# Two-layer trunk: HGRN and LRU mixers with Strassen feed-forward blocks

A Trainium2 kernel in Tile, and a series of changes to it. Each change is traced through the code, then its result is given.

The kernel runs an HGRN mixer, a feed-forward block, an LRU mixer and a second feed-forward block; normalisations are generator jobs that `tick` steps between matmuls. Operands are split into float32r hi and lo tiles, and `gemm` issues three matmuls per pair into a PSUM bank. `ffn` forms seven Strassen products from the `sops` operands held in `slab`, spills hidden tiles and sums to the DRAM tiles `hd` and `wd`, and then walks `seq`, four rounds of NJ entries, where `ahead` issues loads and `items` splits them. Tiles of one tag share its `bufs` slots, Tile derives the waits from the accesses, and `keep` holds chosen instructions in program order.

## The inputs

The reference program's inputs, by name, type and shape:

~~~text
x: float32 [1, 1024, 1024]
norm_mix: float32 [2, 1024]
norm_ffn: float32 [2, 1024]
norm_final: float32 [1024]
hgrn_w_in: float32 [1, 1024, 4096]
hgrn_lb: float32 [2, 1024]
hgrn_norm: float32 [1, 128]
hgrn_w_out: float32 [1, 1024, 1024]
lru_w_in: float32 [1, 1024, 2048]
lru_conv_w: float32 [1, 4, 1024]
lru_conv_b: float32 [1, 1024]
lru_wa: float32 [1, 4, 256, 256]
lru_ba: float32 [1, 1024]
lru_wx: float32 [1, 4, 256, 256]
lru_bx: float32 [1, 1024]
lru_lambda: float32 [1, 1024]
lru_w_out: float32 [1, 1024, 1024]
ffn_w_in: float32 [2, 1024, 5632]
ffn_w_out: float32 [2, 2816, 1024]
~~~

## The kernel

This version passes the check below. Parts that the changes do not touch are left out, as marked.

~~~python
import math
from contextlib import ExitStack
import concourse.bass as bass
import concourse.tile as tile
from concourse import mybir
from concourse.masks import make_identity
from concourse._compat import with_exitstack
F32 = mybir.dt.float32
F32R = mybir.dt.float32r
I32 = mybir.dt.int32
U8 = mybir.dt.uint8
AF = mybir.ActivationFunctionType
ALU = mybir.AluOpType
P = 128
H = 512
EPS = 1e-6
GELU_C = 0.7978845608028654
N_ST, N_OUT = 7000.0, 1500.0
BLO = "010"
DELAY = {
    "n10": (7000.0, 3000.0),
    "n11": (6400.0, 2500.0),
# ... lines 23 to 27 left out
TAILS = (1, 3)
GRP = 4
LASTO = ((0, 0), None, (1, 0), None, (0, 1), (1, 1))
G_PL = 5500.0
LATE = 1
LASTC = 2
N_F, N_G = 2000.0, 2000.0
XC = 8, 0
Q1, Q2, Q3, Q4 = 4000.0, 600.0, 9000.0, 4
W_AT = (4, 6)
AHEAD = 3
NBT = 1
BT = ("F", "slab")
WL = "01000"
G_LV, G_PK, G_PU, G_PO, LAG = 1300.0, 1000.0, 1500.0, 5500.0, 1000.0
# ... lines 43 to 66 left out
):
    nc = tc.nc
    _, S, D = x.shape
    KT = D // P
    NHALF = S // H
    CPH = H // P
    DFF = ffn_w_out.shape[1]
    NH = hgrn_w_in.shape[2] // (4 * P)
    NB = lru_wa.shape[1]
    cp = ctx.enter_context(tc.tile_pool(name="const", bufs=1))
    sp = ctx.enter_context(tc.tile_pool(name="work", bufs=2))
    ps = ctx.enter_context(tc.tile_pool(name="psum", bufs=8, space=bass.MemoryType.PSUM))
    dp = ctx.enter_context(tc.tile_pool(name="spill", bufs=1, space=bass.MemoryType.DRAM))
    keep = tc.keep_in_program_order
    fix = [True]
    def ordered(f):
        def g(*args, **kwargs):
            ins = f(*args, **kwargs)
            return keep(ins) if fix[0] else ins
        return g
    tt = ordered(nc.vector.tensor_tensor)
    ts = ordered(nc.vector.tensor_scalar)
    stt = ordered(nc.vector.scalar_tensor_tensor)
    vcopy = ordered(nc.vector.tensor_copy)
    act = ordered(nc.scalar.activation)
    dma = ordered(nc.sync.dma_start)
    mm = nc.tensor.matmul
    BUFS = {"slab": 57, "x": 16, "raw": 6, "whi": 6, "wlo": 6, "F": 1}
    def t2k(tag, name, dtype=F32):
        return sp.tile([P, H], dtype, tag=tag, name=name, bufs=BUFS.get(tag, 2))
    def slab(name, dtype=F32):
        return t2k("slab", name, dtype)
    def psb(name):
        return ps.tile([P, H], F32, tag="p", name=name, bufs=8)
    def pe(ins):
        return keep(ins)
    ident = cp.tile([P, P], F32, name="ident")
    make_identity(nc, ident[:])
    ones = cp.tile([P, P], F32, name="ones")
    nc.vector.memset(ones[:], 1.0)
    identi = cp.tile([P, P], U8, name="identi")
    nc.vector.tensor_copy(identi[:], ident[:])
    masks = {}
    def make_mask(m):
        mf = t2k("D", f"mf{m}")[:, :P]
        keep(nc.gpsimd.memset(mf, 0.0))
        v = mf.rearrange("p (b h m) -> p b h m", h=2, m=m)[:, :, 1, :]
        keep(nc.gpsimd.memset(v, 1.0))
        nb = P // (2 * m)
        keep(
            nc.gpsimd.affine_select(
                out=v, in_=v, pattern=[[-2 * m, nb], [0, m]], compare_op=ALU.is_ge, fill=0.0, base=0, channel_multiplier=1
            )
        )
        keep(
            nc.gpsimd.affine_select(
                out=v, in_=v, pattern=[[2 * m, nb], [0, m]], compare_op=ALU.is_ge, fill=0.0, base=m - 1, channel_multiplier=-1
            )
        )
        mi = cp.tile([P, P], U8, name=f"mask{m}")
        keep(nc.gpsimd.tensor_copy(mi[:], mf))
        masks[m] = mi
    xT = {}
    xd = {(d, half): dp.tile([P, H], F32, name=f"xd{d}_{half}") for half in range(NHALF) for d in range(KT)}
    def half_of(d, half):
        if (d, half) not in xT:
            xT[d, half] = t2k("x", f"xT{d}_{half}")
        return xT[d, half][:]
    def put_away(d, half):
        nc.sync.dma_start(xd[d, half][:], half_of(d, half))
        del xT[d, half]
    def bring_back(ds, half):
        for d in ds:
            keep(nc.sync.dma_start(half_of(d, half), xd[d, half][:]))
    xr, sq0 = {}, {}
    def load_x(half, d):
        xr[half, d] = slab(f"xr{half}_{d}")
        dma(
            xr[half, d][:].rearrange("p (c f) -> p c f", f=P),
            x[0, half * H : (half + 1) * H, d * P : (d + 1) * P].rearrange("(c p) f -> p c f", p=P),
        )
    def turn_x(half, d):
        pt = psb(f"ptx{half}_{d}")
        for i in range(CPH):
            pe(nc.tensor.transpose(pt[:, i * P : (i + 1) * P], xr[half, d][:, i * P : (i + 1) * P], ident[:]))
        return pt
    def square_x(half, d):
        sq = t2k("A" if d else "u", f"sqx{half}_{d}")
        act(sq[:], xr[half, d][:], AF.Square)
        if d:
            keep(nc.gpsimd.tensor_tensor(sq0[half][:], sq0[half][:], sq[:], ALU.add))
        else:
            sq0[half] = sq
    def factors_x(half):
        st = sp.tile([P, CPH], F32, tag="st0", name=f"st0_{half}")
        sq = sq0[half][:].rearrange("p (c f) -> p c f", f=P)
        keep(nc.vector.tensor_reduce(st[:], sq, mybir.AxisListType.X, ALU.add))
        rs = cp.tile([P, CPH], F32, name=f"rsx{half}")
        vcopy(rs[:], rsqrt(f"n0{half}", st[:], 1.0 / D, CPH))
        return rs[:]
    def split(name, src, tag="slab", lo_engine=None, kept=False):
        hi = t2k({"slab": "slab", "w": "whi"}[tag], f"hi_{name}", F32R)
        lo = t2k({"slab": "slab", "w": "wlo"}[tag], f"lo_{name}", F32R)
        act(hi[:], src, AF.Copy)
        ins = (lo_engine.tensor_tensor if lo_engine else tt)(lo[:], src, hi[:], ALU.subtract)
        if kept:
            keep(ins)
        return hi, lo
    def halves(name, src, lo_engine=None):
        hi, lo = slab(f"hi_{name}", F32R), slab(f"lo_{name}", F32R)
        act(hi[:], src, AF.Copy)
        sub = (lo_engine or nc.vector).tensor_tensor
        return (hi, lo), lambda: keep(sub(lo[:], src, hi[:], ALU.subtract))
    def load(name, src):
        raw = t2k("raw", f"raw_{name}")
        w = raw[:]
        if len(src.shape) == 3:
            w = w.rearrange("p (k f) -> p k f", k=src.shape[1])
        dma(w, src)
        return raw[:]
    def w_cols(name, w, c0, tag="w", lo_engine=None):
        src = w[:, c0 : c0 + P].rearrange("(k p) f -> p k f", p=P)
        raws = [load(f"{name}_{j}", src[:, 4 * j : 4 * j + 4, :]) for j in range(KT // 4)]
        res = []
        for j, raw in enumerate(raws):
            hi, lo = split(f"{name}_{j}", raw, tag, lo_engine)
            res += [(hi[:, k * P : (k + 1) * P], lo[:, k * P : (k + 1) * P]) for k in range(4)]
        return res
    def w_row(name, w, r, lo_engine=None, tag="w"):
        raws = [load(f"{name}_{j}", w[r : r + P, j * H : (j + 1) * H]) for j in range(D // H)]
        res = []
        for j, raw in enumerate(raws):
            hi, lo = split(f"{name}_{j}", raw, tag, lo_engine)
            res += [(hi[:, k * P : (k + 1) * P], lo[:, k * P : (k + 1) * P]) for k in range(4)]
        return res
    clock = [0.0]
    jobs, cores = [], []
    def step(c):
        try:
            c[1] = clock[0] + next(c[0])
        except StopIteration:
            (cores if c in cores else jobs).remove(c)
    def tick(ns):
        clock[0] += ns
        for c in jobs[:]:
            if c[1] <= clock[0]:
                step(c)
        for c in cores[:2]:
            if c[1] <= clock[0]:
                step(c)
    def start(gen):
        c = [gen, clock[0]]
        jobs.append(c)
        return c
    def finish(c):
        while c in jobs:
            step(c)
    def gemm(pt, ops, first=True, last=True, skip=False, ns=648):
        n = len(ops)
        for i, ((wh, wl), (xh, xl)) in enumerate(ops):
            st = (first and i == 0, last and i == n - 1)
            pe(mm(pt, wh, xh, start=st[0], stop=False, skip_group_check=skip))
            pe(mm(pt, wh, xl, start=False, stop=False, skip_group_check=skip))
            pe(mm(pt, wl, xh, start=False, stop=st[1], skip_group_check=skip))
            tick(ns)
    def rsqrt(name, src, scale, n):
        m = sp.tile([P, n], F32, tag="rs_m", name=f"rm_{name}")
        ts(m[:], src, scale, EPS, ALU.mult, ALU.add)
        yi = sp.tile([P, n], I32, tag="rs_i", name=f"ri_{name}")
        ts(yi[:], m[:].bitcast(I32), -0.5, 1597463007.0, ALU.mult, ALU.add)
        y = yi[:].bitcast(F32)
        for it in range(3):
            a = sp.tile([P, n], F32, tag="rs_a", name=f"ra_{name}_{it}")
            yn = sp.tile([P, n], F32, tag="rs_y", name=f"ry_{name}_{it}")
# ... lines 241 to 245 left out
    def norm_stats(name, half):
        acc = t2k("u", f"acc_{name}")
        act(acc[:], half_of(0, half), AF.Square)
        for d in range(1, KT):
            sq = t2k("A", f"sq_{name}_{d}")
            act(sq[:], half_of(d, half), AF.Square)
            tt(acc[:], acc[:], sq[:], ALU.add)
        yield DELAY[name][0]
        st = psb(f"st_{name}")
        for i in range(CPH):
            pe(mm(st[:, i : i + 1], acc[:, i * P : (i + 1) * P], ones[:, 0:1], start=True, stop=True))
        return rsqrt(name, st[:, :CPH], 1.0 / D, CPH)
    def row_scale(name, rs, n_bc):
        dg = sp.tile([P, CPH, P], F32, tag="slab", name=f"dg_{name}", bufs=BUFS["slab"])
# ... lines 260 to 271 left out
    def norm_half(name, wname, wi, half):
        nm = f"{name}{half}"
        rs = yield from norm_stats(nm, half)
        bc = yield from row_scale(nm, rs, DELAY[nm][1])
        hn[half] = []
        for d in range(KT):
            h = slab(f"hf_{nm}_{d}")
            stt(h[:], half_of(d, half), pc(wname, wi * KT + d), bc[:], ALU.mult, ALU.mult)
            hi, lo = split(f"hn_{nm}_{d}", h[:], lo_engine=nc.gpsimd if d % 2 else None)
            hn[half].append((hi[:], lo[:]))
            yield 0.0
    sops = {}
    def norm_strassen(name, wname, wi, half):
# ... lines 285 to 288 left out
        def normed(d):
            h = slab(f"hs_{nm}_{d}")
            ins = stt(h[:], half_of(d, half), pc(wname, wi * KT + d), bc[:], ALU.mult, ALU.mult)
            if half:
                keep(ins)
            put_away(d, half)
            return h
        if half == 0:
            sops["f"] = []
            for d in range(KT):
                h = normed(d)
                sops["f"].append(h)
                key = "11" if d < K2 else "21"
                sops.setdefault(key, []).append(split(f"b_{nm}_{d}", h[:], lo_engine=nc.gpsimd))
            return
        b11, b21 = sops["f"][:K2], sops["f"][K2:]
        pool = nc.gpsimd.tensor_tensor
        b12, t = [], []
        def part(key, j, src, on_pool=False):
            r, low = halves(f"{key}_{nm}_{j}", src[:], nc.gpsimd if on_pool else None)
            def end():
                low()
                sops.setdefault(key, []).append(r)
            return end
        def step_22(j):
            t.append(normed(K2 + j))
            return part("22", j, t[j])
        def step_12(j):
            b12.append(normed(j))
        def step_t3(j):
            keep(tt(t[j][:], t[j][:], b12[j][:], ALU.subtract))
            return part("t3", j, t[j])
        def step_t2(j):
            keep(tt(t[j][:], t[j][:], b11[j][:], ALU.add))
            return part("t2", j, t[j])
        low = None
# ... lines 325 to 337 left out
        for j in range(K2):
            pool(b11[j][:], b12[j][:], b11[j][:], ALU.subtract)
            pool(b21[j][:], t[j][:], b21[j][:], ALU.subtract)
        for key, v in (("t1", b11), ("t4", b21)):
            for j in range(K2):
                part(key, j, v[j], key == "t4")()
                yield 0.0
    def hn_ops(ws, half):
        return list(zip(ws, hn[half]))
    def add_x(d, half, po):
        xs = half_of(d, half)
        tt(xs, xs, po[:], ALU.add)
    rates = []
    def lower_bounds():
        lbm, lb0, lb1, omlb = small("lbm"), small("lb0"), small("lb1"), small("omlb")
        tt(lbm[:], pcs("lb", 0, KT), pcs("lb", KT, KT), ALU.max)
        tt(lb0[:], pcs("lb", 0, KT), lbm[:], ALU.subtract)
        tt(lb1[:], pcs("lb", KT, KT), lbm[:], ALU.subtract)
        act(lb0[:], lb0[:], AF.Exp)
        act(lb1[:], lb1[:], AF.Exp)
        tt(lb0[:], lb0[:], lb1[:], ALU.add)
        nc.vector.reciprocal(lb0[:], lb0[:])
        tt(omlb[:], lb1[:], lb0[:], ALU.mult)
        return omlb
    def hgrn(norms, after):
        w_in, w_out = hgrn_w_in[0], hgrn_w_out[0]
        KD = NH * P
        operand, side, second, factors, raws = norms
        ws0, omlb = [], []
        ats = [sp.tile([P, CPH, P], F32, tag="slab", name=f"at{i}", bufs=BUFS["slab"]) for i in range(2)]
        n_at = [0]
        state = {}
        def core(h, half, hd, qt, ft, kt, vt, sink, flags):
# ... lines 371 to 460 left out
            ss = sp.tile([P, CPH], F32, tag="ss", name=f"ss_{nm}")
# ... lines 462 to 482 left out
        def drain(n=0):
            while len(cores) > n:
                step(cores[0])
        def drain_tail(n=0):
            for c in cores[: max(len(cores) - n, 0)]:
                while c in cores and not c[2]["tail"]:
                    step(c)
        def value_split(hp, j, raw, lo_engine=None):
            hi, lo = split(f"v{hp}_{j}", raw, "w", lo_engine, bool(lo_engine))
            return [(hi[:, k * 2 * P : (k + 1) * 2 * P], lo[:, k * 2 * P : (k + 1) * 2 * P]) for k in range(2)]
        def value_weights(hp):
            raws = [value_load(hp, j) for j in range(KT // 2)]
            return [w for j, raw in enumerate(raws) for w in value_split(hp, j, raw)]
        def values_out(hp, half, c2, pv):
            vt = slab(f"vt_{hp}_{half}_{c2}")
            for cc in range(2):
                q = slice(cc * 2 * P, (cc + 1) * 2 * P)
                c = 2 * c2 + cc
                act(vt[:, q], pv[:, q], AF.Copy, scale=factors.get(factors.rs, half)[:, c : c + 1])
            return vt
# ... lines 503 to 525 left out
        def values(hp, half, wv):
            vt = []
            for c2 in range(CPH // 2):
                pv = psb(f"pv_{hp}_{half}_{c2}")
                for cc in range(2):
                    t = slice((2 * c2 + cc) * P, (2 * c2 + cc + 1) * P)
                    ops = [((xh[:, t], xl[:, t]), w) for (xh, xl), w in zip(hn[half], wv)]
                    gemm(pv[:, cc * 2 * P : (cc + 1) * 2 * P], ops, ns=327)
                if c2 == 0 and hp:
                    drain_tail(1 - half)
                vt.append(values_out(hp, half, c2, pv))
            return vt
        def unit(h, half, hd, ws, vt, sink):
            wf, wq, wg = ws
            nm = f"{h}_{half}"
            def projected(n, w, o):
                pt = psb(f"p{n}_{nm}")
                gemm(pt[:], hn_ops(w, half))
                tt(o[:], pt[:], factors.get(factors.bc, half)[:], ALU.mult)
            def silu(o, name):
                sg = t2k("A", f"sg_{name}")
                act(sg[:], o[:], AF.Sigmoid)
                tt(o[:], o[:], sg[:], ALU.mult)
                return o
# ... lines 550 to 563 left out
            def gate():
                gt = slab(f"g_{nm}")
                projected("g", wg, gt)
                if not late:
                    drain(1)
                flags["g"] = silu(gt, f"g{nm}")
# ... lines 570 to 575 left out
        def out_w(hp, j, tag="w"):
            res = []
            for h in (2 * hp, 2 * hp + 1):
                hi, lo = split(f"ho{h}_{j}", load(f"ho{h}_{j}", w_out[h * P : (h + 1) * P, j * H : (j + 1) * H]), tag, nc.gpsimd)
                res.append((hi, lo))
            return res
        def out_half(hps, j, wss, hf):
            G = H // P
# ... lines 584 to 596 left out
        def out_pair(hp, j, ws, halves=range(NHALF)):
            for hf in halves:
                out_half([hp], j, [ws], hf)
        sinks = []
        for h in range(NH):
# ... lines 602 to 622 left out
            if h == 0:
                while len(hn[1]) < KT:
                    step(factors.job)
                vts.append(values(hp, 1, wv))
            gates.append(unit(h, 1, hd, ws, vts[1], sink))
            for g in gates:
                if g:
                    g()
            if hd == 0 and 0 < h < NH - 2:
                for j in range(D // H):
                    out_pair(hp - 1, j, out_w(hp - 1, j))
# ... lines 634 to 663 left out
    def lru(norms, after):
        w_in, w_out = lru_w_in[0], lru_w_out[0]
        TB = lru_wa.shape[2] // P
        W = NB * TB * P
        tails, carry = {}, {}
        nhz, ncz = rates
        def conv_half(n, half, ws):
            res = []
            for i in range(TB):
# ... lines 673 to 683 left out
                if half + 1 < NHALF:
                    tails[c] = sp.tile([P, 3], F32, tag="tail", name=f"tail_{nm}")
# ... lines 686 to 688 left out
        def conv_w(n):
            return [w_cols(f"u{n * TB + i}", w_in, W + (n * TB + i) * P, "w", nc.gpsimd) for i in range(TB)]
        def gelu_w(c, tag="w"):
            return w_cols(f"y{c}", w_in, c * P, tag, nc.gpsimd)
        def gelu2(c, half, wy):
            nm = f"{c}_{half}"
            py = psb(f"py_{nm}")
            gemm(py[:], hn_ops(wy, half))
            y2 = slab(f"y2_{nm}")
            act(y2[:], py[:], AF.Square, scale=math.sqrt(0.044715))
            stt(y2[:], y2[:], 1.0, py[:], ALU.add, ALU.mult)
            act(y2[:], y2[:], AF.Tanh, scale=GELU_C)
            stt(y2[:], y2[:], 1.0, py[:], ALU.add, ALU.mult)
            return y2
        def recur(n, ucs, y2s, res, hold):
            wab = []
            for gname, w in (("a", lru_wa[0]), ("x", lru_wx[0])):
                raw = load(f"{gname}{n}", w[n].rearrange("(k p) f -> p k f", p=P))
                wab.append(split(f"{gname}{n}", raw, "w", nc.gpsimd))
            for half in range(NHALF):
                gates, ths = [], []
                for i in range(TB):
                    c = n * TB + i
                    nm = f"{c}_{half}"
                    for gi, bname in enumerate(("ba", "bx")):
                        pg = psb(f"pg{gi}_{nm}")
                        wh, wl = wab[gi]
                        cols = [slice((k * TB + i) * P, (k * TB + i + 1) * P) for k in range(TB)]
                        us = [ucs[half][k][1] for k in range(TB)]
                        gemm(
                            pg[:],
                            [((wh[:, q], wl[:, q]), (u[0][:], u[1][:])) for q, u in zip(cols, us)],
                        )
                        g = t2k("E" if gi else "B", f"gt{gi}_{nm}")
# ... lines 723 to 735 left out
                for i in range(TB):
# ... lines 737 to 740 left out
                    keep(act(th[:], th[:], AF.Sqrt))
                    nc.gpsimd.tensor_tensor(ig[:], ig[:], uc[:], ALU.mult)
                    tt(th[:], th[:], ig[:], ALU.mult)
                    hs = t2k("A", f"hs_{nm}")
# ... lines 745 to 747 left out
                    if half + 1 < NHALF:
                        carry[c] = sp.tile([P, 1], F32, tag="carry", name=f"carry_{nm}")
# ... lines 750 to 754 left out
        def mixed(n, i, half, y2s, res, hold):
            y2 = y2s[i, half]
            stt(y2[:], hold[i, half][:], 0.5, y2[:], ALU.mult, ALU.mult)
            res[i, half] = split(f"my{n * TB + i}_{half}", y2[:])
        def project(n, my, ws, halves=range(NHALF)):
            for d in range(KT):
                for hf in halves:
                    po = psb(f"po_l{n}_{d}_{hf}")
                    ms = [my[i, hf] for i in range(len(ws))]
                    gemm(po[:], [(w[d], (m[0][:], m[1][:])) for w, m in zip(ws, ms)])
                    add_x(d, hf, po)
        def project_w(n, tag="w"):
            return [w_row(f"lo{n}_{i}", w_out, (n * TB + i) * P, nc.gpsimd, tag) for i in range(TB)]
        finish(norms[0])
        prev = None
        for n in range(NB):
# ... lines 771 to 794 left out
            if n == NB - 1:
                wl = project_w(n, "slab")
                rec = recur(n, ucs, y2s, my, hold)
                for what in LASTO:
                    if not what:
                        next(rec, None)
                        continue
                    i, half = what
                    wys[i] = wys.get(i) or gelu_w(c0 + i)
                    y2s[what] = gelu2(c0 + i, half, wys[i])
                    if what in hold:
# ... lines 806 to 808 left out
            for half in recur(n, ucs, y2s, my, hold):
                for i in range(1, TB):
                    if (i, half) in y2s:
                        continue
                    wys[i] = wys.get(i) or gelu_w(c0 + i)
                    y2s[i, half] = gelu2(c0 + i, half, wys[i])
                    mixed(n, i, half, y2s, my, hold)
# ... lines 816 to 830 left out
    def ffn(l, norms, after):
        w_in, w_out = ffn_w_in[l], ffn_w_out[l]
        NF = DFF // P
        K2 = KT // 2
        add = nc.gpsimd.tensor_tensor
        spilled = lambda n: [dp.tile([P, H], F32, name=f"{n}d{l}_{j}") for j in range(NF // 2)]
        hd = {k: spilled(f"h{k}") for k in ("b11", "b21", "b22", "t1", "t2", "t3", "t4")}
        wd = {k: spilled(f"w{k}") for k in ("s1", "s2", "s3", "s4")}
        def products(pts, name, srcs, op, first=True, w_lo=None):
            ws = [split(f"{name}_{i}", src, "w", w_lo) for i, src in enumerate(srcs)]
            for k in range(K2):
                q = slice(k * P, (k + 1) * P)
                while len(sops.get(op, ())) <= k:
                    step(norms[1])
                for pt, (hi, lo) in zip(pts, ws):
                    xh, xl = sops[op][k]
                    gemm(pt[:], [((hi[:, q], lo[:, q]), (xh[:], xl[:]))], first and k == 0, True, True)
        def product(pt, name, src, op, first=True):
            products([pt], name, [src], op, first)
        def quarter(f, up, j):
            src = w_in[j * D // 2 : (j + 1) * D // 2, up * DFF + f * P : up * DFF + (f + 1) * P]
            return load(f"fi{l}_{f}_{up}_{j}", src.rearrange("(k p) f -> p k f", p=P))
        def begin(f, c11=None):
            nm = f"{l}_{f}"
            c11 = c11 or t2k("x", f"c11_{nm}")
            a11, a12 = quarter(f, 0, 0), quarter(f, 0, 1)
            pa, pb = psb(f"pa_{nm}"), psb(f"pb_{nm}")
            w_lo = nc.gpsimd if f < 3 and BLO[f] == "1" else None
            products([pa], f"a11_{nm}", [a11], "11", True, w_lo)
            products([pb], f"a12_{nm}", [a12], "21", True, w_lo)
            act(c11[:], pa[:], AF.Copy)
            tt(c11[:], c11[:], pb[:], ALU.add)
            act(c11[:], c11[:], AF.Silu)
            return a11, a12, pa, c11
        def sums(f, a11, a12):
            a21, a22 = quarter(f, 1, 0), quarter(f, 1, 1)
            s1, s2 = t2k("D", f"s1_{l}_{f}")[:], t2k("E", f"s2_{l}_{f}")[:]
            add(s1, a21, a22, ALU.add)
            add(s2, s1, a11, ALU.subtract)
            add(a12, a12, s2, ALU.subtract)
            add(a11, a11, a21, ALU.subtract)
            return s1, s2, a11, a12, a22
        hidden, later = {}, []
        def spill(where, t):
            nc.sync.dma_start(where[:], t)
        def store(f, half, t):
            key = f"b{f % 2 + 1}{2 - half}"
            hidden[f, half] = t
            if key != "b12":
                spill(hd[key][f // 2], t[:])
            if (f ^ 1, half ^ 1) in hidden and len([k for k in hidden if k[0] // 2 == f // 2]) == 4:
                later.append((x_sums, f // 2))
        def x_sums(j):
            b12, b11, b22, b21 = [hidden.pop((f, half))[:] for f in (2 * j, 2 * j + 1) for half in range(2)]
            add(b11, b12, b11, ALU.subtract)
            spill(hd["t1"][j], b11)
            add(b12, b22, b12, ALU.subtract)
            spill(hd["t3"][j], b12)
            add(b22, b22, b11, ALU.subtract)
            spill(hd["t2"][j], b22)
            add(b21, b21, b22, ALU.subtract)
            spill(hd["t4"][j], b21)
        def w_sums(j):
            a = {}
            for r in range(2):
                for c in range(2):
                    a[r, c] = t2k("x", f"da{l}_{j}_{r}{c}")
                    src = w_out[(2 * j + c) * P : (2 * j + c + 1) * P, r * H : (r + 1) * H]
                    nc.sync.dma_start(a[r, c][:], src)
            a11, a12, a21, a22 = [a[k][:] for k in ((0, 0), (0, 1), (1, 0), (1, 1))]
            add(a22, a21, a22, ALU.add)
            spill(wd["s1"][j], a22)
            add(a21, a11, a21, ALU.subtract)
            spill(wd["s3"][j], a21)
            add(a11, a22, a11, ALU.subtract)
            spill(wd["s2"][j], a11)
            add(a12, a12, a11, ALU.subtract)
            spill(wd["s4"][j], a12)
        def sums_due():
            while later:
                f, j = later.pop(0)
                f(j)
        def rest(f, a11, a12, pa, c11, then=None):
            nm = f"{l}_{f}"
            s1, s2, s3, s4, a22 = sums(f, a11, a12)
            if then:
                then()
            pc_, pd = psb(f"pc_{nm}"), psb(f"pd_{nm}")
            product(pa, f"s2_{nm}", s2, "t2", False)
            sums_due()
            u2 = t2k("x", f"u2_{nm}")
            act(u2[:], pa[:], AF.Copy)
            product(pc_, f"s1_{nm}", s1, "t1")
            product(pa, f"s3_{nm}", s3, "t3", False)
            u3 = t2k("u", f"u3_{nm}")
            act(u3[:], pa[:], AF.Copy)
            c22 = t2k("u", f"c22_{nm}")
            tt(c22[:], u3[:], pc_[:], ALU.add)
            product(pd, f"a22_{nm}", a22, "t4")
            tt(u3[:], u3[:], pd[:], ALU.subtract)
            tt(c11[:], c11[:], u3[:], ALU.mult)
            store(f, 0, c11)
            product(pc_, f"s4_{nm}", s4, "22", False)
            tt(u2[:], u2[:], pc_[:], ALU.add)
            act(u2[:], u2[:], AF.Silu)
            tt(u2[:], u2[:], c22[:], ALU.mult)
            store(f, 1, u2)
        def rest_pair(begun):
            F2 = range(len(begun))
            ss = [sums(f, *begun[f][:2]) for f in F2]
            banks = lambda n: [psb(f"{n}_{l}_{f}") for f in F2]
            col = lambda i: [t[i] for t in ss]
            p3, p7 = banks("p3"), banks("p7")
            products(p3, f"s4_{l}", col(3), "22", True, WLO[0])
            products(p7, f"s3_{l}", col(2), "t3", True, WLO[1])
            pas = [b[2] for b in begun]
            products(pas, f"s2_{l}", col(1), "t2", False, WLO[2])
            u2, u3 = [], []
            for f in F2:
                u2.append(t2k("x", f"u2_{l}_{f}"))
                u3.append(t2k("u", f"u3_{l}_{f}"))
                act(u2[f][:], pas[f][:], AF.Copy)
                tt(u3[f][:], u2[f][:], p7[f][:], ALU.add)
                tt(u2[f][:], u2[f][:], p3[f][:], ALU.add)
            p5, p4 = banks("p5"), banks("p4")
            products(p5, f"s1_{l}", col(0), "t1", True, WLO[3])
            for f in F2:
                tt(u2[f][:], u2[f][:], p5[f][:], ALU.add)
                act(u2[f][:], u2[f][:], AF.Silu)
                c22 = t2k("x", f"c22_{l}_{f}")
                tt(c22[:], u3[f][:], p5[f][:], ALU.add)
                tt(c22[:], c22[:], u2[f][:], ALU.mult)
                store(f, 1, c22)
            products(p4, f"a22_{l}", col(4), "t4", True, WLO[4])
            for f in F2:
                c11 = begun[f][3]
                tt(u3[f][:], u3[f][:], p4[f][:], ALU.subtract)
                tt(c11[:], c11[:], u3[f][:], ALU.mult)
                store(f, 0, c11)
        NJ, DG, TAIL = NF // 2, KT // 2, TAILS[l]
        sub, plus = ALU.subtract, ALU.add
        def fetch(name, src, tag="slab"):
            t = t2k(tag, f"ld_{name}")
            keep(nc.sync.dma_start(t[:], src))
            return t[:]
        def w_part(name, f, cols, tag="raw"):
            return fetch(name, w_out[f * P : (f + 1) * P, cols * H : (cols + 1) * H], tag)
        def pair(name, wsrc, xsrc, w_lo, tag):
            w = split(f"w{name}", wsrc, tag, w_lo)
            return w, split(f"x{name}", xsrc)
        def mul(pt, ops, first=False, tiles=range(DG), c=slice(0, H)):
            (wh, wl), (xh, xl) = ops
            for i in tiles:
                q = slice(i * P, (i + 1) * P)
                gemm(pt[i][:, c], [((wh[:, q], wl[:, q]), (xh[:, c], xl[:, c]))], first, True, True, c_ns(c))
        def c_ns(c):
            return 648.0 * (c.stop - c.start) / H
        def loads(r, j):
            nm = f"{l}_{r}_{j}"
            top, bot = 2 * j, 2 * j + 1
            if r == 0:
                tags = ("x", "x") if j < 2 else ("raw", "raw") if j < 3 else ("raw", "slab")
                a11, b11 = w_part(f"a11{nm}", top, 0, tags[0]), fetch(f"b11{nm}", hd["b11"][j][:], tags[1])
                return a11, b11, w_part(f"a12{nm}", bot, 0, tags[0]), fetch(f"b21{nm}", hd["b21"][j][:], tags[1])
            if r == 3:
                return w_part(f"a22{nm}", bot, 1), fetch(f"t4{nm}", hd["t4"][j][:])
            keys = (("s2", "t2"), ("s1", "t1")) if r == 1 else (("s3", "t3"), ("s4", "b22"))
            return [fetch(f"{k}{nm}", d[k][j][:], t) for ks in keys for k, d, t in zip(ks, (wd, hd), ("raw", "slab"))]
        def items(n, r, j, ld):
            nm = f"{l}_{r}_{j}"
            tag = "w" if r == 0 and j < 2 else "slab"
            first = pair(f"1{nm}", ld[0], ld[1], None if n < 4 else nc.gpsimd, tag)
            return first, pair(f"2{nm}", ld[2], ld[3], None, tag) if len(ld) > 2 else None
        def close_a(r):
            for i in range(DG):
                d, half = [(i, 1), (i, 0), (DG + i, 0), (DG + i, 1)][r]
                add_x(d, half, pa[i])
        def close_b(r):
            for i in range(DG):
                d, half = [(i, 1), (DG + i, 0), (i, 0)][r]
                add_x(d, half, pb[i])
        seq = [(r, j) for r in range(4) for j in range(NJ)]
        lds, its = {}, {}
        backs = {(0, 6): [(0, 1)], (1, 6): [(0, 0), (DG, 0)], (3, 4): [(DG, 1)]}
        def ahead(n, n_ld):
            if n in lds and n not in its:
                its[n] = items(n, *seq[n], lds[n])
            for m in range(n + 1, min(n + n_ld + 1, len(seq))):
                if m not in lds:
                    for d, half in backs.get(seq[m], ()):
                        bring_back(range(d, d + DG), half)
                    lds[m] = loads(*seq[m])
        WLO = [nc.gpsimd if c == "1" else None for c in WL]
        finish(norms[0])
        ex = [t2k(BT[i], f"c11_{l}_{2 + i}") for i in range(NBT)]
        begun = [begin(0), begin(1)] + [begin(2 + i, ex[i]) for i in range(NBT)]
        finish(norms[1])
        rest_pair(begun[:2])
        for f in range(2, 2 + NBT):
            rest(f, quarter(f, 0, 0), quarter(f, 0, 1), *begun[f][2:])
        made = []
        for f in range(2 + NBT, NF - 1):
            if f % 2 or f in (4, 8):
                later.append((w_sums, len(made)))
                made.append(f)
            rest(f, *begin(f))
        b0 = begin(NF - 1)
        for n in range(2):
            lds[n] = loads(*seq[n])
        rest(NF - 1, *b0, lambda: lds.update({2: loads(*seq[2])}))
        for n in range(2):
            its[n] = items(n, *seq[n], lds[n])
        sops.clear()
        pa, pb = [[psb(f"p{n}_{l}_{i}") for i in range(DG)] for n in "ab"]
        res = []
        late = None
        for n, (r, j) in enumerate(seq):
            ahead(n + 2, 3)
            if n == 5:
                sums_due()
            for m in (3, 4, 5) if r == 3 else ():
                ahead(n + m, 1)
            ia, ib = its[n]
            if n < len(seq) - TAIL:
                mul(pa, ia, n == 0)
            elif n == len(seq) - 1:
                NC = CPH // LASTC if l else CPH
                if l:
                    final_squares(1, range(DG), 0, CPH)
                for c0 in range(0, CPH, NC):
                    c = slice(c0 * P, (c0 + NC) * P)
                    for i in range(DG):
                        for m in range(TAIL):
                            mul(pa, its[n - TAIL + 1 + m][0], tiles=[i], c=c)
                        if l:
                            xs = half_of(DG + i, 1)[:, c]
                            tt(xs, xs, pa[i][:, c], ALU.add)
                    if l:
                        res.append(start(after(1, c0, NC, DG)))
            if late:
                rb, jb, ops = late
                mul(pb, ops, rb < 2 and jb == 0)
                if jb == NJ - 1:
                    close_b(rb)
                    if rb == 2:
                        res.append(start(after(0)))
            late = ib and (r, j, ib)
            if j == NJ - 1 and (l == 0 or r < 3):
                close_a(r)
        return res if l else res + [start(after(1))]
    accs = {}
    def final_squares(half, ds, c0, n):
        q = slice(c0 * P, (c0 + n) * P)
        if half not in accs:
            accs[half] = t2k("u", f"accf{half}")
        acc = accs[half][:, q]
# ... lines 1087 to 1097 left out
        for d in ds:
            xs = half_of(d, half)[:, q]
            act(xs, xs, AF.Copy, scale=pc("fin", d))
    def final(half, c0=0, n=CPH, first=0):
        nm = f"fin{half}_{c0}"
        final_squares(half, range(first, KT), c0, n)
        yield N_ST if half == 0 else N_F
        st = psb(f"st_{nm}")
# ... lines 1106 to 1113 left out
        for i in range(n):
            t0 = half * H + (c0 + i) * P
            for g in range(KT // 4):
# ... lines 1117 to 1120 left out
                ot = slab(f"ot{nm}_{i}_{g}")
                if g % 2 and (half == 0 or c0):
                    ts(ot[:], pt[:], rs[:, i : i + 1], None, ALU.mult)
                else:
# ... lines 1125 to 1128 left out
    phases = [
        (hgrn, lambda hf: norm_strassen("n1", "ffn", 0, hf)),
        (lambda n, ah: ffn(0, n, ah), lambda hf: norm_half("n2", "mix", 1, hf)),
        (lru, lambda hf: norm_strassen("n3", "ffn", 1, hf)),
        (lambda n, ah: ffn(1, n, ah), final),
    ]
    vecs = [
# ... lines 1136 to 1147 left out
    mix = cp.tile([P, 2 * KT], F32, name="mix")
    nrows = sum(v.shape[0] for _, v in vecs)
    prm = cp.tile([P, nrows], F32, name="prm")
    col = {"mix": 0}
    def load_rows():
        r0 = 0
        for name, v in vecs:
            dma(rows[r0 : r0 + v.shape[0], :], v)
            col[name] = r0
            r0 += v.shape[0]
    def turn_rows(o, src, n):
        pt = psb("prm_ps")
        pe(nc.tensor.transpose(pt[:, :n], src[:n, :], ident[:n, :n]))
        vcopy(o[:, :n], pt[:, :n])
    def pc(name, i):
        t = mix if name == "mix" else prm
        return t[:, col[name] + i : col[name] + i + 1]
    def pcs(name, i, n):
        return prm[:, col[name] + i : col[name] + i + n]
    def small(name, n=KT):
        return cp.tile([P, n], F32, name=name)
    def value_load(hp, j):
        src = hgrn_w_in[0][:, 2 * NH * P + hp * 2 * P : 2 * NH * P + (hp + 1) * 2 * P]
        return load(f"v{hp}_{j}", src.rearrange("(k p) f -> p k f", p=P)[:, 2 * j : 2 * j + 2, :])
    class factors:
        rs, bc, job = {}, {}, None
        @staticmethod
        def get(which, half):
            while half not in which:
                step(factors.job)
            return which[half]
    hn.update({0: [], 1: []})
    def operand(half, d):
        pt = turn_x(half, d)
        hi, lo = slab(f"hi_x{half}_{d}", F32R), slab(f"lo_x{half}_{d}", F32R)
        act(hi[:], pt[:], AF.Copy, scale=pc("mix", d))
        stt(lo[:], pt[:], pc("mix", d), hi[:], ALU.mult, ALU.subtract)
        if d % 8 < XC[half]:
            vcopy(half_of(d, half), pt[:])
        else:
            act(half_of(d, half), pt[:], AF.Copy)
        hn[half].append((hi[:], lo[:]))
    def scales(half, n_bc):
        factors.rs[half] = factors_x(half)
        bc = yield from row_scale(f"n0{half}", factors.rs[half], n_bc)
        factors.bc[half] = slab(f"bc0_{half}")
        act(factors.bc[half][:], bc[:], AF.Copy)
    first_scales = scales(0, 0.0)
    def side(k):
        if k < 4:
            square_x(0, 2 * k)
            square_x(0, 2 * k + 1)
        else:
            square_x(1, 2 * k - 8)
            square_x(1, 2 * k - 7)
        if k == 5:
            next(first_scales)
    def second():
        yield Q1
        next(first_scales, None)
        turn_rows(prm, rows, nrows)
        for d in range(KT):
            operand(1, d)
            yield Q2
            if d == Q4:
                last = scales(1, 0.0)
                next(last)
        yield Q3
        next(last, None)
# ... lines 1217 to 1231 left out
_INS = [
# ... lines 1233 to 1236 left out
_OUTS = [((1, 1024, 1024), "float32")]
def kernel(**inputs):
# ... lines 1239 to 1245 left out
    for name in _INS:
        a = _np.ascontiguousarray(inputs[name])
        arrays[f"in_{name}_dram"] = a
        args.append(nc.dram_tensor(f"in_{name}_dram", a.shape, _mybir.dt.from_np(a.dtype), kind="ExternalInput").ap())
    for i, (shape, dtype) in enumerate(_OUTS):
        dt = _mybir.dt.from_np(_np.dtype(dtype))
        args.append(nc.dram_tensor(f"out_{i}_dram", shape, dt, kind="ExternalOutput").ap())
# ... lines 1253 to 1257 left out
~~~

## The check

Each version is built for the chip and then run in the instruction-level simulator with its race detector on. The run must end, and the outputs must be finite and agree with the reference within bounds. A version can fail by a data race (a PSUM bank conflict among them), a semaphore race, a deadlock, NaN or inf, wrong values, a read of memory that it has not written, or a refusal by the build. The simulator fills memory that was never written with NaN and refuses most reads of bytes that still belong to an earlier tile. Tile gives a tile its slot at its first write; tiles of one tag take their slots in the order in which the code first writes them, while other ready work may be reordered; a deadlock over slots is found when the kernel is built.

## Change 1, to the kernel above

~~~diff
--- before.py
+++ after.py
@@ -910,11 +910,9 @@
             while later:
                 f, j = later.pop(0)
                 f(j)
-        def rest(f, a11, a12, pa, c11, then=None):
+        def rest(f, a11, a12, pa, c11):
             nm = f"{l}_{f}"
             s1, s2, s3, s4, a22 = sums(f, a11, a12)
-            if then:
-                then()
             pc_, pd = psb(f"pc_{nm}"), psb(f"pd_{nm}")
             product(pa, f"s2_{nm}", s2, "t2", False)
             sums_due()
@@ -973,7 +971,7 @@
             t = t2k(tag, f"ld_{name}")
             keep(nc.sync.dma_start(t[:], src))
             return t[:]
-        def w_part(name, f, cols, tag="raw"):
+        def w_part(name, f, cols, tag="slab"):
             return fetch(name, w_out[f * P : (f + 1) * P, cols * H : (cols + 1) * H], tag)
         def pair(name, wsrc, xsrc, w_lo, tag):
             w = split(f"w{name}", wsrc, tag, w_lo)
@@ -989,17 +987,17 @@
             nm = f"{l}_{r}_{j}"
             top, bot = 2 * j, 2 * j + 1
             if r == 0:
-                tags = ("x", "x") if j < 2 else ("raw", "raw") if j < 3 else ("raw", "slab")
-                a11, b11 = w_part(f"a11{nm}", top, 0, tags[0]), fetch(f"b11{nm}", hd["b11"][j][:], tags[1])
-                return a11, b11, w_part(f"a12{nm}", bot, 0, tags[0]), fetch(f"b21{nm}", hd["b21"][j][:], tags[1])
+                tag = "x" if j < 2 else "slab"
+                a11, b11 = w_part(f"a11{nm}", top, 0, tag), fetch(f"b11{nm}", hd["b11"][j][:], tag)
+                return a11, b11, w_part(f"a12{nm}", bot, 0, tag), fetch(f"b21{nm}", hd["b21"][j][:], tag)
             if r == 3:
                 return w_part(f"a22{nm}", bot, 1), fetch(f"t4{nm}", hd["t4"][j][:])
             keys = (("s2", "t2"), ("s1", "t1")) if r == 1 else (("s3", "t3"), ("s4", "b22"))
-            return [fetch(f"{k}{nm}", d[k][j][:], t) for ks in keys for k, d, t in zip(ks, (wd, hd), ("raw", "slab"))]
+            return [fetch(f"{k}{nm}", d[k][j][:]) for ks in keys for k, d in zip(ks, (wd, hd))]
         def items(n, r, j, ld):
             nm = f"{l}_{r}_{j}"
             tag = "w" if r == 0 and j < 2 else "slab"
-            first = pair(f"1{nm}", ld[0], ld[1], None if n < 4 else nc.gpsimd, tag)
+            first = pair(f"1{nm}", ld[0], ld[1], None if n < 2 else nc.gpsimd, tag)
             return first, pair(f"2{nm}", ld[2], ld[3], None, tag) if len(ld) > 2 else None
         def close_a(r):
             for i in range(DG):
@@ -1013,13 +1011,13 @@
         lds, its = {}, {}
         backs = {(0, 6): [(0, 1)], (1, 6): [(0, 0), (DG, 0)], (3, 4): [(DG, 1)]}
         def ahead(n, n_ld):
-            if n in lds and n not in its:
+            for m in range(n_ld + 1):
+                if n + m < len(seq) and n + m not in lds:
+                    for d, half in backs.get(seq[n + m], ()):
+                        bring_back(range(d, d + DG), half)
+                    lds[n + m] = loads(*seq[n + m])
+            if n < len(seq) and n not in its:
                 its[n] = items(n, *seq[n], lds[n])
-            for m in range(n + 1, min(n + n_ld + 1, len(seq))):
-                if m not in lds:
-                    for d, half in backs.get(seq[m], ()):
-                        bring_back(range(d, d + DG), half)
-                    lds[m] = loads(*seq[m])
         WLO = [nc.gpsimd if c == "1" else None for c in WL]
         finish(norms[0])
         ex = [t2k(BT[i], f"c11_{l}_{2 + i}") for i in range(NBT)]
@@ -1037,16 +1035,18 @@
         b0 = begin(NF - 1)
         for n in range(2):
             lds[n] = loads(*seq[n])
-        rest(NF - 1, *b0, lambda: lds.update({2: loads(*seq[2])}))
+        rest(NF - 1, *b0)
         for n in range(2):
             its[n] = items(n, *seq[n], lds[n])
         sops.clear()
         pa, pb = [[psb(f"p{n}_{l}_{i}") for i in range(DG)] for n in "ab"]
         res = []
         late = None
+        ahead(0, 3)
         for n, (r, j) in enumerate(seq):
+            ahead(n + 1, 3)
             ahead(n + 2, 3)
-            if n == 5:
+            if n == 2:
                 sums_due()
             for m in (3, 4, 5) if r == 3 else ():
                 ahead(n + m, 1)
~~~

The down-projection loads move from `raw` to `slab` apart from the `x` ones, `ahead` issues its loads before `items` and is called more often, the `then` load goes, and `sums_due()` runs at `n == 2`. Two things are to be checked: whether the `slab` tiles held by loads and splits get slots in first-write order, and whether every `hd` and `wd` spill precedes its load.

In rounds 0 to 2 an entry of `seq` loads four `slab` tiles and its `items` writes eight; entries 0 and 1 load into `x` and write four. `ahead(n + 2, 3)` loads up to entry n + 5 and then builds `its[n + 2]`. In code order the live tiles are 16 loads, 24 split tiles of entries n to n + 2 and four of `late`: 44 of 57. In round 3 an entry needs only two loads and four split tiles: with the extra `ahead` calls 24 split tiles, four loads and four of `late` make 32, and at most 18 tiles of `norm_half` and `row_scale` live at once make 50. The `sops` operands have their last matmuls in `begin(NF - 1)` and `rest(NF - 1, *b0)`, coded before. Loads and splits therefore get slots in first-write order.

`store` spills "b11", "b21" and "b22" inside `rest_pair` and the `rest` calls, and each `w_sums` is queued before a `rest` whose `sums_due()` runs it. Only `x_sums(NJ - 1)` remains after the last `rest`. It runs at `n == 2`, while its first reader, entry 2·NJ − 1, is loaded at n = 2·NJ − 6. `backs` names j = 6, so NJ is 7 or more and that is n = 8 or later. Every spill precedes its load.

Verdict: it passes the check.

Result: the version passed the check.

## Change 2, on top of change 1

~~~diff
--- before.py
+++ after.py
@@ -910,9 +910,11 @@
             while later:
                 f, j = later.pop(0)
                 f(j)
-        def rest(f, a11, a12, pa, c11):
+        def rest(f, a11, a12, pa, c11, then=None):
             nm = f"{l}_{f}"
             s1, s2, s3, s4, a22 = sums(f, a11, a12)
+            if then:
+                then()
             pc_, pd = psb(f"pc_{nm}"), psb(f"pd_{nm}")
             product(pa, f"s2_{nm}", s2, "t2", False)
             sums_due()
@@ -971,7 +973,7 @@
             t = t2k(tag, f"ld_{name}")
             keep(nc.sync.dma_start(t[:], src))
             return t[:]
-        def w_part(name, f, cols, tag="slab"):
+        def w_part(name, f, cols, tag="raw"):
             return fetch(name, w_out[f * P : (f + 1) * P, cols * H : (cols + 1) * H], tag)
         def pair(name, wsrc, xsrc, w_lo, tag):
             w = split(f"w{name}", wsrc, tag, w_lo)
@@ -997,7 +999,7 @@
         def items(n, r, j, ld):
             nm = f"{l}_{r}_{j}"
             tag = "w" if r == 0 and j < 2 else "slab"
-            first = pair(f"1{nm}", ld[0], ld[1], None if n < 2 else nc.gpsimd, tag)
+            first = pair(f"1{nm}", ld[0], ld[1], None if n < 4 else nc.gpsimd, tag)
             return first, pair(f"2{nm}", ld[2], ld[3], None, tag) if len(ld) > 2 else None
         def close_a(r):
             for i in range(DG):
@@ -1035,18 +1037,16 @@
         b0 = begin(NF - 1)
         for n in range(2):
             lds[n] = loads(*seq[n])
-        rest(NF - 1, *b0)
+        rest(NF - 1, *b0, lambda: lds.update({2: loads(*seq[2])}))
         for n in range(2):
             its[n] = items(n, *seq[n], lds[n])
         sops.clear()
         pa, pb = [[psb(f"p{n}_{l}_{i}") for i in range(DG)] for n in "ab"]
         res = []
         late = None
-        ahead(0, 3)
         for n, (r, j) in enumerate(seq):
-            ahead(n + 1, 3)
             ahead(n + 2, 3)
-            if n == 2:
+            if n == 5:
                 sums_due()
             for m in (3, 4, 5) if r == 3 else ():
                 ahead(n + m, 1)
~~~

The `then` load of `seq[2]`, `raw` for the last round's weights, and `sums_due()` at `n == 5` return, and the extra `ahead` calls go, while the load-first `ahead` stays. Two things are to be checked: whether the `slab` loads of `seq[2]` inside `rest` find slots beside the live `sops` operands, and whether `ahead(n + 2, 3)` alone fills `lds` and `its` before each use.

`_OUTS` gives D = 1024, so KT is 8 and K2 is 4: each of the seven operand keys of `sops` holds four hi and four lo tiles, 56 in all. `then` runs in `rest` after `sums`. By that line "11" and "21" have had their last matmuls in `begin(NF - 1)`, which frees 16 tiles. The keys "t2", "t1", "t3", "t4" and "22" are still to be read, 40 tiles. The four `slab` loads of `seq[2]` make 44 of 57, so they find slots.

`lds` is filled for entries 0 to 2 and `its` for 0 and 1 before the loop. Iteration n calls `ahead(n + 2, 3)`, which loads whatever is missing from n + 2 to n + 5 and then builds `its[n + 2]`. From n = 2 on `its[n]` is thus built at least two iterations before `ia, ib = its[n]`. With 16 loads, 24 split tiles and four of `late`, `slab` holds 44. In `raw` only round 3 loads, one tile per entry with four entries unsplit, so six slots suffice.

Verdict: it passes the check.

Result: the version passed the check.

## Change 3, to the kernel above

~~~diff
--- before.py
+++ after.py
@@ -1044,7 +1044,9 @@
         pa, pb = [[psb(f"p{n}_{l}_{i}") for i in range(DG)] for n in "ab"]
         res = []
         late = None
+        ahead(0, 3)
         for n, (r, j) in enumerate(seq):
+            ahead(n + 1, 3)
             ahead(n + 2, 3)
             if n == 5:
                 sums_due()
~~~

An `ahead(0, 3)` before the loop and an `ahead(n + 1, 3)` in each iteration are added, with the tags and `ahead` itself unchanged. Two things are to be checked: whether the `raw` loads issued before `items` of `seq[2]` fit the six `raw` slots without waiting on splits ordered behind them in `slab`, and whether each entry of `its` is still built exactly once before use.

`then` loads `seq[2]` with `tags` ("raw", "raw"), four of the six `raw` slots. The new `ahead(0, 3)` finds entries 1 and 2 in `lds` and loads entry 3, whose two weights take the last two slots. In iteration 0 `ahead(1, 3)` loads entry 4, and its `w_part(f"a11{nm}", top, 0, tags[0])` asks for a seventh `raw` slot. The splits that read entries 2 and 3 are coded only from `ahead(2, 3)` on.

Those splits write hi and lo tiles in `slab`, and `slab` tiles are first written in code order. Entry 4's b11 load, a `slab` tile, comes before them, and `keep` in `fetch` holds that DMA behind the a11 DMA on `nc.sync`. So a11 waits for a `raw` release, the release for a split, the split for b11, and b11 for a11.

The test `n not in its` does build each entry once, but the build cannot get past the load of entry 4: the kernel deadlocks.

Verdict: it deadlocks.

Result: the version deadlocked.

~~~text
DeadlockException: Deadlock detected!
Tile ld_a110_0_4_9893 (needed by I-9894, InstDMACopy from kernel.py::974) is waiting for a slot of tag 'raw' of pool 'work' (bufs=6); all of that tag's slots are held by ld_a110_0_2_9742, ld_a110_0_3_9885, ld_a120_0_2_9746, ld_a120_0_3_9889, ld_b110_0_2_9744, ld_b210_0_2_9748.
If the tiles on a line above must be live at the same time, raise bufs= for their tag or give some of them another tag.
  line 1255, in kernel: with _tile.TileContext(nc) as tc:
~~~

## Change 4, to the kernel above

~~~diff
--- before.py
+++ after.py
@@ -973,7 +973,7 @@
             t = t2k(tag, f"ld_{name}")
             keep(nc.sync.dma_start(t[:], src))
             return t[:]
-        def w_part(name, f, cols, tag="raw"):
+        def w_part(name, f, cols, tag="slab"):
             return fetch(name, w_out[f * P : (f + 1) * P, cols * H : (cols + 1) * H], tag)
         def pair(name, wsrc, xsrc, w_lo, tag):
             w = split(f"w{name}", wsrc, tag, w_lo)
@@ -989,13 +989,13 @@
             nm = f"{l}_{r}_{j}"
             top, bot = 2 * j, 2 * j + 1
             if r == 0:
-                tags = ("x", "x") if j < 2 else ("raw", "raw") if j < 3 else ("raw", "slab")
-                a11, b11 = w_part(f"a11{nm}", top, 0, tags[0]), fetch(f"b11{nm}", hd["b11"][j][:], tags[1])
-                return a11, b11, w_part(f"a12{nm}", bot, 0, tags[0]), fetch(f"b21{nm}", hd["b21"][j][:], tags[1])
+                tag = "x" if j < 2 else "raw" if j < 3 else "slab"
+                a11, b11 = w_part(f"a11{nm}", top, 0, tag), fetch(f"b11{nm}", hd["b11"][j][:], tag)
+                return a11, b11, w_part(f"a12{nm}", bot, 0, tag), fetch(f"b21{nm}", hd["b21"][j][:], tag)
             if r == 3:
                 return w_part(f"a22{nm}", bot, 1), fetch(f"t4{nm}", hd["t4"][j][:])
             keys = (("s2", "t2"), ("s1", "t1")) if r == 1 else (("s3", "t3"), ("s4", "b22"))
-            return [fetch(f"{k}{nm}", d[k][j][:], t) for ks in keys for k, d, t in zip(ks, (wd, hd), ("raw", "slab"))]
+            return [fetch(f"{k}{nm}", d[k][j][:]) for ks in keys for k, d in zip(ks, (wd, hd))]
         def items(n, r, j, ld):
             nm = f"{l}_{r}_{j}"
             tag = "w" if r == 0 and j < 2 else "slab"
@@ -1044,7 +1044,9 @@
         pa, pb = [[psb(f"p{n}_{l}_{i}") for i in range(DG)] for n in "ab"]
         res = []
         late = None
+        ahead(0, 3)
         for n, (r, j) in enumerate(seq):
+            ahead(n + 1, 3)
             ahead(n + 2, 3)
             if n == 5:
                 sums_due()
~~~

Down-projection loads use `slab` instead of `raw`, except `seq[2]` which stays in `raw` and the first two which stay in `x`, and two further `ahead` calls are added. Two things are to be checked: whether the loads issued before the splits of `seq[2]` all get `slab` slots, and whether the four `raw` tiles of `seq[2]` coexist with those `rest` loads through `quarter`.

`ahead(0, 3)` loads entry 3 and `ahead(1, 3)` entry 4, four `slab` tiles each; then `ahead(2, 3)` splits entry 2 into eight `slab` tiles before it loads entry 5. With the eight x splits of entries 0 and 1 that is 24 when `items` ends. Later, 24 split tiles of entries n to n + 2, 12 loads and four of `late` make 40 of 57; round 3 has 30, and 18 of `norm_half` and `row_scale` make 48. The `sops` readers are all coded before the loop, so every load gets a slot.

In `rest`, `sums` has read a21 for the last time when `then` runs, so three `raw` tiles stay: a11 holding s3, a12 holding s4, and a22. Three loads of `seq[2]` take the other slots. The fourth takes the slot that the split of s3 frees in `product(pa, f"s3_{nm}", s3, "t3", False)`. That split writes `whi` and `wlo`, reads nothing of `seq[2]`, and runs on ScalarE and VectorE, which the Trainium skill's page on the big picture gives instruction streams of their own. The waiting DMA does not hold it, so the tiles coexist.

Verdict: it passes the check.

Result: the version passed the check.

## Change 5, to the kernel above

~~~diff
--- before.py
+++ after.py
@@ -1037,16 +1037,18 @@
         b0 = begin(NF - 1)
         for n in range(2):
             lds[n] = loads(*seq[n])
-        rest(NF - 1, *b0, lambda: lds.update({2: loads(*seq[2])}))
+        rest(NF - 1, *b0)
         for n in range(2):
             its[n] = items(n, *seq[n], lds[n])
         sops.clear()
         pa, pb = [[psb(f"p{n}_{l}_{i}") for i in range(DG)] for n in "ab"]
         res = []
         late = None
+        ahead(0, 3)
         for n, (r, j) in enumerate(seq):
+            ahead(n + 1, 3)
             ahead(n + 2, 3)
-            if n == 5:
+            if n == 2:
                 sums_due()
             for m in (3, 4, 5) if r == 3 else ():
                 ahead(n + m, 1)
~~~

The `seq[2]` load is no longer made inside `rest`, `ahead(0, 3)` and `ahead(n + 1, 3)` are added, and `sums_due()` runs at `n == 2`. Two things are to be checked: whether the `raw` loads of `seq[2]` to `seq[4]` get slots without waiting on splits whose `slab` tiles come later, and whether the sums still queued in `later` are spilled before any load reads them.

Before the loop `lds` now holds only entries 0 and 1. `ahead(0, 3)` loads entry 2 with `tags` ("raw", "raw"), four `raw` tiles, and entry 3 with ("raw", "slab"), two more: six of six. In iteration 0 `ahead(1, 3)` passes over `its[1]`, which exists, and goes on to load entry 4, whose a11 needs a seventh `raw` slot. `items` for entry 2 is coded after it, in `ahead(2, 3)`.

The splits in that `items` call first write `slab` tiles, and entry 4's b11 load is an earlier `slab` tile in the code. `keep` puts the b11 DMA behind the a11 DMA on `nc.sync`. Hence a11 waits for a release of entry 2 or 3, the release waits for a split, the split waits for b11's first write, and b11 waits for a11.

The sums are in order: only `x_sums(NJ - 1)` is queued, and `n == 2` lies well before the load of entry 2·NJ − 1. The slots stop the build first, in iteration 0.

Verdict: it deadlocks.

Result: the version deadlocked.

~~~text
DeadlockException: Deadlock detected!
Tile ld_a110_0_4_9893 (needed by I-9894, InstDMACopy from kernel.py::974) is waiting for a slot of tag 'raw' of pool 'work' (bufs=6); all of that tag's slots are held by ld_a110_0_2_9877, ld_a110_0_3_9885, ld_a120_0_2_9881, ld_a120_0_3_9889, ld_b110_0_2_9879, ld_b210_0_2_9883.
If the tiles on a line above must be live at the same time, raise bufs= for their tag or give some of them another tag.
  line 1255, in kernel: with _tile.TileContext(nc) as tc:
~~~

## Change 6, on top of change 2

~~~diff
--- before.py
+++ after.py
@@ -973,7 +973,7 @@
             t = t2k(tag, f"ld_{name}")
             keep(nc.sync.dma_start(t[:], src))
             return t[:]
-        def w_part(name, f, cols, tag="raw"):
+        def w_part(name, f, cols, tag="slab"):
             return fetch(name, w_out[f * P : (f + 1) * P, cols * H : (cols + 1) * H], tag)
         def pair(name, wsrc, xsrc, w_lo, tag):
             w = split(f"w{name}", wsrc, tag, w_lo)
@@ -989,7 +989,7 @@
             nm = f"{l}_{r}_{j}"
             top, bot = 2 * j, 2 * j + 1
             if r == 0:
-                tag = "x" if j < 2 else "slab"
+                tag = "x" if j < 2 else "raw" if j < 3 else "slab"
                 a11, b11 = w_part(f"a11{nm}", top, 0, tag), fetch(f"b11{nm}", hd["b11"][j][:], tag)
                 return a11, b11, w_part(f"a12{nm}", bot, 0, tag), fetch(f"b21{nm}", hd["b21"][j][:], tag)
             if r == 3:
@@ -1044,7 +1044,9 @@
         pa, pb = [[psb(f"p{n}_{l}_{i}") for i in range(DG)] for n in "ab"]
         res = []
         late = None
+        ahead(0, 3)
         for n, (r, j) in enumerate(seq):
+            ahead(n + 1, 3)
             ahead(n + 2, 3)
             if n == 5:
                 sums_due()
~~~

Last-round weights move from `raw` to `slab`, the `seq[2]` loads move from `slab` to `raw`, and `ahead(0, 3)` and `ahead(n + 1, 3)` are added. Two things are to be checked: whether the four `raw` tiles loaded by `then` get slots beside the `quarter` tiles of `rest`, and whether `slab` holds the loads that `ahead` issues before it builds the matching `items`.

When `then` runs, `begin(NF - 1)` and `sums` have loaded four `quarter` tiles, and `add(a11, a11, a21, ALU.subtract)` was the last reader of a21. Three `raw` tiles stay live: s3 in a11, s4 in a12, and a22. Of the four `seq[2]` loads three fit the six slots at once. The fourth follows the split of s3, which `product(pa, f"s3_{nm}", s3, "t3", False)` makes on ScalarE and VectorE into `whi` and `wlo`. That split needs neither a `raw` slot nor `seq[2]`, so the slot comes free.

Before the first `items` in the loop, `ahead(0, 3)`, `ahead(1, 3)` and `ahead(2, 3)` load entries 3, 4 and 5, 12 `slab` tiles. The x splits of entries 0 and 1 hold eight, and the splits of entry 2 add eight: 28 of 57. Later 16 loads, 24 split tiles and four of `late` give 44; round 3 has 32, and 18 of `norm_half` and `row_scale` make 50. No entry after `seq[2]` uses `raw`, so no load stands in `raw` before the splits that would free it.

Verdict: it passes the check.

Result: the version passed the check.

## Change 7, on top of change 1

~~~diff
--- before.py
+++ after.py
@@ -955,7 +955,7 @@
             for f in F2:
                 tt(u2[f][:], u2[f][:], p5[f][:], ALU.add)
                 act(u2[f][:], u2[f][:], AF.Silu)
-                c22 = t2k("x", f"c22_{l}_{f}")
+                c22 = t2k("slab", f"c22_{l}_{f}")
                 tt(c22[:], u3[f][:], p5[f][:], ALU.add)
                 tt(c22[:], c22[:], u2[f][:], ALU.mult)
                 store(f, 1, c22)
~~~

In `rest_pair`, the two `c22` tiles are allocated from `slab` instead of `x`. Two things are to be checked: whether `slab` has slots for both `c22` tiles beside the `sops` operands that later calls of `rest` still read, and whether the release of each `c22` by `x_sums` can be reached without a further `slab` slot.

`finish(norms[1])` precedes `rest_pair(begun[:2])`, so every `sops` operand is written before a `c22` tile. `_OUTS` gives D = 1024, hence K2 = 4, and the seven operand keys hold 7 × 4 × 2 = 56 `slab` tiles. Later calls of `begin` read "11" and "21", and later calls of `rest` read the other five, so none is free. The `c22` of f = 0 takes slot 57 of 57; the `c22` of f = 1 needs a 58th.

The first `c22` is released by `x_sums(0)`, run from `sums_due()` in the next `rest`. Its `add(b22, b22, b11, ALU.subtract)` reads the first `c22` and the c11 of f = 1, whose final `tt(c11[:], c11[:], u3[f][:], ALU.mult)` is behind `tt(u3[f][:], u3[f][:], p4[f][:], ALU.subtract)`, which may overwrite `u3[1]` only after the second `c22` write has read it. The `sops` readers in later calls wait too: in the next `rest`, `c22` needs the `u` slot that `u3[1]` holds, `product(pc_, f"s4_{nm}", s4, "22", False)` waits for that `c22` to read `pc_`, and `keep` holds the later matmuls behind it. The write waits for a slot, and each release waits, through `u3[1]`, for the write: a deadlock.

Verdict: it deadlocks.

Result: the version deadlocked.

~~~text
DeadlockException: Deadlock detected!
Tile c22_0_1_6632 (needed by I-6633, InstTensorTensor from kernel.py::84) is waiting for a slot of tag 'slab' of pool 'work' (bufs=57); all of that tag's slots are held by c22_0_0_6626, hi_22_n11_0_6294, hi_22_n11_1_6303, hi_22_n11_2_6326, hi_22_n11_3_6336, hi_b_n10_0_5924, hi_b_n10_1_5931, hi_b_n10_2_5938, hi_b_n10_3_5945, hi_b_n10_4_5952, hi_b_n10_5_5959, hi_b_n10_6_5966, hi_b_n10_7_5973, hi_t1_n11_0_6426, hi_t1_n11_1_6430, hi_t1_n11_2_6434, hi_t1_n11_3_6438, hi_t2_n11_0_6398, hi_t2_n11_1_6403, hi_t2_n11_2_6408, hi_t2_n11_3_6413, hi_t3_n11_0_6350, hi_t3_n11_1_6368, hi_t3_n11_2_6382, hi_t3_n1 [cut]
Tile c22_0_2_6749 (needed by I-6750, InstTensorTensor from kernel.py::84) is waiting for a slot of tag 'u' of pool 'work' (bufs=2); all of that tag's slots are held by u3_0_1_6584, u3_0_2_6747.
[cut]
~~~

## Change 8, on top of change 1

~~~diff
--- before.py
+++ after.py
@@ -993,7 +993,7 @@
             if r == 3:
                 return w_part(f"a22{nm}", bot, 1), fetch(f"t4{nm}", hd["t4"][j][:])
             keys = (("s2", "t2"), ("s1", "t1")) if r == 1 else (("s3", "t3"), ("s4", "b22"))
-            return [fetch(f"{k}{nm}", d[k][j][:]) for ks in keys for k, d in zip(ks, (wd, hd))]
+            return [fetch(f"{k}{nm}", d[k][j][:], t) for ks in keys for k, d, t in zip(ks, (wd, hd), ("raw", "slab"))]
         def items(n, r, j, ld):
             nm = f"{l}_{r}_{j}"
             tag = "w" if r == 0 and j < 2 else "slab"
~~~

In the second and third rounds, the `wd` loads take `raw` while the `hd` loads stay in `slab`. Two things are to be checked: whether the `raw` tiles loaded by `ahead` before it builds the next `items` fit in six slots, and whether the split that frees a `raw` tile can get its `slab` slots without waiting on a load queued earlier.

In this version `ahead(n + 2, 3)` issues loads through entry n + 5 before it builds `its[n + 2]`. A round 1 entry now loads s2 and s1 into `raw`. At n = NJ − 3, `ahead(NJ - 1, 3)` has loaded entries NJ, NJ + 1 and NJ + 2, which are j = 0, 1 and 2 of round 1: six `raw` tiles of six. At n = NJ − 2, `ahead(NJ, 3)` comes to entry NJ + 3, and its s2 needs a seventh slot. `items` for entry NJ, the first reader of any of the six, stands after that loop in the same call.

The splits of entry NJ first write hi and lo tiles in `slab`. The t2 load of entry NJ + 3 is a `slab` tile coded before them, and `keep` in `fetch` holds its DMA behind the s2 DMA on `nc.sync`. So s2 waits for a `raw` release, the release waits for a split, the split waits in `slab` order for t2, and t2 waits for s2. No step can move, and the build deadlocks.

Verdict: it deadlocks.

Result: the version deadlocked.

~~~text
DeadlockException: Deadlock detected!
Tile ld_s20_1_3_10337 (needed by I-10338, InstDMACopy from kernel.py::972) is waiting for a slot of tag 'raw' of pool 'work' (bufs=6); all of that tag's slots are held by ld_s10_1_0_10197, ld_s10_1_1_10245, ld_s10_1_2_10293, ld_s20_1_0_10193, ld_s20_1_1_10241, ld_s20_1_2_10289.
If the tiles on a line above must be live at the same time, raise bufs= for their tag or give some of them another tag.
  line 1253, in kernel: with _tile.TileContext(nc) as tc:
~~~
